# A change to a kernel

A Trainium2 kernel in raw Bass. Each change is traced through the code before it is run; then its result is given, and at the end why.

## The inputs

From the reference program:

~~~python
D_MODEL = 2048
BATCH = 1
SEQ = 256
DEPTH = 1
N_MIXERS = 2
GM_WIDTH = D_MODEL
GM_GROUPS = 8
GM_GROUP_DIM = GM_WIDTH // GM_GROUPS
GM_CHUNK = 128
NSA_HEAD_DIM = 128
NSA_HEADS = D_MODEL // NSA_HEAD_DIM
NSA_KV_HEADS = 4
NSA_GQA = NSA_HEADS // NSA_KV_HEADS
CMP_LEN = 32
CMP_STRIDE = 16
SEL_BLK = 64
SEL_TOPN = 16
SEL_LOCAL = 2
WINDOW = 512
Q_BLK = 128
FORCE = 1.0e4
NSA_Q_DIM = NSA_HEADS * NSA_HEAD_DIM
NSA_KV_DIM = NSA_KV_HEADS * NSA_HEAD_DIM
NSA_IN_DIM = NSA_Q_DIM + 6 * NSA_KV_DIM + 3 * NSA_HEADS
N_GROUPS = 4
EXP_PER_GROUP = 8
N_EXPERTS = N_GROUPS * EXP_PER_GROUP
TOP_K = 2
D_EXPERT = 512
MOE_BLK = 256
EPS = 1e-6
NEG = -1e30
kernel_name = "hybrid_gmlp_nsa_hmoe"
_drawn_inputs = setup_inputs
def setup_inputs(seed: int = 0) -> dict:
    key = jax.random.key(seed)
    keys = list(jax.random.split(key, 32))
    def nrm(shape, scale):
        return jax.random.normal(keys.pop(), shape, jnp.float32) * scale
    n_a = (DEPTH + N_MIXERS - 1) // N_MIXERS
    n_b = DEPTH // N_MIXERS
    Dh = NSA_HEAD_DIM
    return {
        "x": nrm((BATCH, SEQ, D_MODEL), 1.0),
        "norm_mix": 1.0 + nrm((DEPTH, D_MODEL), 0.02),
        "norm_ffn": 1.0 + nrm((DEPTH, D_MODEL), 0.02),
        "norm_final": 1.0 + nrm((D_MODEL,), 0.02),
        "a_w_in": nrm((n_a, D_MODEL, 2 * GM_WIDTH), D_MODEL ** -0.5),
        "a_ln_g": 1.0 + nrm((n_a, GM_WIDTH), 0.02),
        "a_ln_b": nrm((n_a, GM_WIDTH), 0.02),
        "a_w_s": nrm((n_a, GM_GROUPS, GM_CHUNK, GM_CHUNK), GM_CHUNK ** -0.5),
        "a_b_s": 1.0 + nrm((n_a, GM_GROUPS, GM_CHUNK), 0.02),
        "a_w_out": nrm((n_a, GM_WIDTH, D_MODEL), GM_WIDTH ** -0.5),
        "b_w_in": nrm((n_b, D_MODEL, NSA_IN_DIM), D_MODEL ** -0.5),
        "b_ck_pe": nrm((n_b, CMP_LEN, Dh), 0.1),
        "b_ck_w1": nrm((n_b, CMP_LEN * Dh, Dh), (CMP_LEN * Dh) ** -0.5),
        "b_ck_w2": nrm((n_b, Dh, Dh), Dh ** -0.5),
        "b_cv_pe": nrm((n_b, CMP_LEN, Dh), 0.1),
        "b_cv_w1": nrm((n_b, CMP_LEN * Dh, Dh), (CMP_LEN * Dh) ** -0.5),
        "b_cv_w2": nrm((n_b, Dh, Dh), Dh ** -0.5),
        "b_w_out": nrm((n_b, NSA_Q_DIM, D_MODEL), NSA_Q_DIM ** -0.5),
        "r_w_group": nrm((DEPTH, D_MODEL, N_GROUPS), D_MODEL ** -0.5),
        "r_b_group": nrm((DEPTH, N_GROUPS), 0.01),
        "r_w_exp": nrm((DEPTH, D_MODEL, N_EXPERTS), D_MODEL ** -0.5),
        "r_b_exp": nrm((DEPTH, N_EXPERTS), 0.01),
        "e_w_gate": nrm((DEPTH, N_EXPERTS, D_MODEL, D_EXPERT), D_MODEL ** -0.5),
        "e_w_up": nrm((DEPTH, N_EXPERTS, D_MODEL, D_EXPERT), D_MODEL ** -0.5),
        "e_w_down": nrm((DEPTH, N_EXPERTS, D_EXPERT, D_MODEL), D_EXPERT ** -0.5),
    }
def setup_inputs(seed=0):
    import zlib
    import numpy as np
    out = dict(_drawn_inputs(seed))
    spreads = {}
    factors = {'norm_final': 7.455,
     'a_ln_g': 20.812,
     'a_ln_b': 18.211,
     'a_b_s': 10.853,
     'r_b_group': 20.909,
     'r_b_exp': 16.46,
     'norm_ffn': 6.285}
    for name, (base, spread) in spreads.items():
        noise = np.random.default_rng([zlib.crc32(name.encode()), seed]).standard_normal(out[name].shape)
        drawn = base * np.exp(spread * noise) if base else spread * noise
        out[name] = jnp.asarray(drawn.astype(out[name].dtype))
    for name, factor in factors.items():
        out[name] = (out[name] * factor).astype(out[name].dtype)
    return out
~~~

## The kernel

This version passes the check below. Parts that the changes do not touch are left out, as marked.

~~~python
from contextlib import ExitStack
import concourse.bass as bass
from concourse import mybir
# ... lines 4 to 9 stand in the diff
AX_X = mybir.AxisListType.X
P = 128
EPS = 1e-6
CAP = 32
BIG = 1.0e30
def hybrid_layer(nc, x, norm_mix, norm_ffn, norm_final, w_in, ln_g, ln_b, w_s, b_s, w_out,
                 r_w_group, r_b_group, r_w_exp, r_b_exp, e_gate, e_up, e_down, out):
    _, T, D = x.shape
    NT = T // P
    KD = D // P
    NBLK = 512
    NB = D // NBLK
    GRP = w_s.shape[1]
    GD = D // GRP
    NGRP = r_w_group.shape[2]
    NEXP = r_w_exp.shape[2]
    EPG = NEXP // NGRP
    NR = NGRP + NEXP
    FE = e_gate.shape[3]
    FT = FE // P
    KC = 4
    HC = 8
    NQ = P // CAP
    MAXP = T // CAP
    NCH = 6
    NSLOT = 10
    IN_ACC = 9
    NCHUNK = NCH * NEXP
# ... lines 38 to 42 left out
    with ExitStack() as ctx:
        def sem(name):
            return ctx.enter_context(nc.semaphore(name))
        def sb(name, shape, dt=F32, stack=ctx):
            return stack.enter_context(nc.sbuf_tensor(name, shape, dt))
        slot = [sb(f"slot{i}", [P, 4096]) for i in range(5)]
        h = sb("h", [P, NT, D])
        ident = sb("ident", [P, P])
        before = sb("before", [P, P], BF16)
        ones_bf = sb("ones_bf", [P, P], BF16)
        iota_cap = sb("iota_cap", [P, CAP])
        arena = sb("arena", [P, 2944])
        def part(lo, hi, pattern=None, **sizes):
# ... lines 56 to 61 left out
        sel = part(1536, 1664, "p (a t c) -> p a t c", a=2, t=NT)
# ... lines 63 to 65 left out
        w_router = part(0, KD * NR, "p (k n) -> p k n", k=KD)
        rt = part(KD * NR, KD * NR + 10 * NT * NEXP, "p (i t e) -> p i t e", i=10, t=NT)
        square = (part(576, 1088), part(1088, 1600))
        h_T = part(1920, 2944, "p (k t) -> p k t", k=KC)
# ... lines 70 to 81 left out
        sumsq_h = sb("sumsq_h", [P, NT, NB])
        sumsq_o = sb("sumsq_o", [P, NT, NB])
        eps_col = sb("eps_col", [P, 1])
        iota_e = sb("iota_e", [P, NT, NEXP])
        mask = sb("mask", [P, NT, NEXP], BF16)
        rank_of = sb("rank_of", [P, NT, NEXP])
        weight_of = sb("weight_of", [P, NT, NEXP])
        count_f = sb("count_f", [P, NEXP])
        n_extra_i = sb("n_extra_i", [P, 1], I32)
        pass_e_i = sb("pass_e_i", [P, MAXX], I32)
# ... lines 92 to 105 stand in the diff
            ws_raw = sb("ws_raw", [P, GRP, P], F32, mixer)
            ws_T = sb("ws_T", [P, GRP, P], F32, mixer)
            xT_first = sb("xT_first", [P, 2, KD // 2, T], F32R, mixer)
            w_raw = sb("w_raw", [P, 4, 2, NBLK], F32, mixer)
            xT_second = sb("xT_second", [P, 2, KD // 2, T], F32R, mixer)
            w_hi = sb("w_hi", [P, 2, 2, NBLK], F32R, mixer)
            w_lo = sb("w_lo", [P, 2, 2, NBLK], F32R, mixer)
        slot += [sb(f"slot{i}", [P, 4096]) for i in range(5, NSLOT)]
# ... lines 114 to 117 left out
        def xT_part(part, k, n):
            half, k = (xT_first, xT_second)[k // (KD // 2)], k % (KD // 2)
            return half[:, part, k, :] if n == 1 else half[:, part, k:k + n, :]
        def xhi(k, n=1):
            return xT_part(0, k, n)
        def xlo(k, n=1):
            return xT_part(1, k, n)
        OUT = ctx.enter_context(nc.psum_tensor("scattered_out", [P, NB * NBLK], F32))
        bank = [OUT[:, i * NBLK:(i + 1) * NBLK] for i in range(4)]
        bank += [ctx.enter_context(nc.psum_tensor(f"bank{i}", [P, NBLK], F32)) for i in range(4, 8)]
        Z = [[bank[0], bank[1]], [bank[2], bank[3]]]
        X = bank[4:8]
        L = bank[6:8]
        R = bank[4]
        COUNTS = slice(128, 128 + NEXP)
        O = bank[0:4]
        XE, GU, TRX, Y = bank[4], bank[5], bank[6], bank[7]
        TRG = GU[:, 256:512]
        O_LAST = [XE, GU, TRX, Y]
        x_in = [sem(f"x_in{q}") for q in range(NB)]
        raw_in = [sem(f"raw_in{s}") for s in range(4)]
        chunk_in = [sem(f"chunk_in{s}") for s in range(NSLOT + 1)]
        last_in = sem("last_in")
        cols_in, cols_ps, cols_done, g_rows_in = sem("cols_in"), sem("cols_ps"), sem("cols_done"), sem("g_rows_in")
        ws_in, router_in, ln_in, final_in = sem("ws_in"), sem("router_in"), sem("ln_in"), sem("final_in")
        consts, ws_masked = sem("consts"), sem("ws_masked")
        xt_ps, xt_hi, xt_lo = sem("xt_ps"), sem("xt_hi"), sem("xt_lo")
        hi_done, lo_done, w_used = sem("hi_done"), sem("lo_done"), sem("w_used")
        v_ready, u_ready, y_done = sem("v_ready"), sem("u_ready"), sem("y_done")
        ln_step, ln_done, var_done, std_done = sem("ln_step"), sem("ln_done"), sem("var_done"), sem("std_done")
        wst_ps, wst_done = sem("wst_ps"), sem("wst_done")
        sv_ps, sv_done = sem("sv_ps"), sem("sv_done")
        yt_ps, yt_hi, yt_lo = sem("yt_ps"), sem("yt_hi"), sem("yt_lo")
        sumsq_x_done, rms_x_done, rstd_x_done = sem("sumsq_x_done"), sem("rms_x_done"), sem("rstd_x_done")
        h_done, sumsq_h_done = sem("h_done"), sem("sumsq_h_done")
        ht_ps, ht_act, ht_dve = sem("ht_ps"), sem("ht_act"), sem("ht_dve")
        router_w_ready, count_f_ready = sem("router_w_ready"), sem("count_f_ready")
        ssq_h_done, rms_h_done = sem("ssq_h_done"), sem("rms_h_done")
        logits_ps, mask_done, ranks_ps, exp_in, exp_done = (
            sem("logits_ps"), sem("mask_done"), sem("ranks_ps"), sem("exp_in"), sem("exp_done"))
        r_step, extra_ready, p_step, passes_ready = sem("r_step"), sem("extra_ready"), sem("p_step"), sem("passes_ready")
        w1_done, w2_done, weights_ready = sem("w1_done"), sem("w2_done"), sem("weights_ready")
        sel_ready, scat_ready, xe_ps, xe_ready = sem("sel_ready"), sem("scat_ready"), sem("xe_ps"), sem("xe_ready")
        xeT_ps, xeT_ready, scat_ps, scatT_ready = sem("xeT_ps"), sem("xeT_ready"), sem("scat_ps"), sem("scatT_ready")
        gu_half, gu_ps, gu_ready, tr_ps = sem("gu_half"), sem("gu_ps"), sem("gu_ready"), sem("tr_ps")
# ... lines 163 to 168 stand in the diff
        x_scattered, x_add, x_iota = sem("x_scattered"), sem("x_add"), sem("x_iota")
        acc_g_done, out_ready_act = sem("acc_g_done"), sem("out_ready_act")
        ssq_o_done, ssq_o_sum, rms_o_done, rstd_o_done, out_ready, out_stored = (
            sem("ssq_o_done"), sem("ssq_o_sum"), sem("rms_o_done"), sem("rstd_o_done"), sem("out_ready"), sem("out_stored"))
        def w_in_half(col, hc):
            return w_in[0, hc * 2 * P:(hc + 1) * 2 * P, bass.ds(col, NBLK)].rearrange("(j p) n -> p j n", p=P)
        def w_out_half(col, hc):
            return w_out[0, hc * 2 * P:(hc + 1) * 2 * P, col:col + NBLK].rearrange("(j p) n -> p j n", p=P)
        def expert_chunk(i):
            e, c = i // NCH, i % NCH
            if c < 4:
                w, a = (e_gate, e_up)[c % 2], c // 2
                return w[0, e, a * D // 2:(a + 1) * D // 2, :].rearrange("(p k) n -> p k n", k=8)
            return e_down[0, e, (c - 4) * 256:(c - 3) * 256, :].rearrange("(p b) n -> p b n", b=2)
        def chunk_at(i):
            if i < IN_ACC:
                return i, 0
            if i == IN_ACC:
                return NSLOT, 0
            if i == IN_ACC + 1:
                return NSLOT - 1, 0
            n = i - (IN_ACC + 2)
            return n % NSLOT, n // NSLOT + 1
        def chunk_tile(i):
            where = (slot + [acc[:, :, :].rearrange("p t d -> p (t d)")])[chunk_at(i)[0]]
            return where[:, :].rearrange("p (k n) -> p k n", k=8 if i % NCH < 4 else 2)
# ... lines 195 to 200 stand in the diff
                n_some = eng.value_load(n_extra_i[0:1, 0:1], min_val=1, max_val=MAXX)
                with eng.Fori(0, n_some) as i:
                    body(i)
                eng.nop()
            with eng.Else():
                eng.nop()
        def gather_columns(t, j):
            half = h[:, t, (j // 2) * D // 2:(j // 2 + 1) * D // 2].rearrange("q (p k) -> q p k", k=8)
            return half[:, :, (j % 2) * KC:(j % 2 + 1) * KC]
# ... lines 210 to 213 left out
        def _(sp):
            def load_half(src, n, hc, fresh=False):
                if not fresh:
                    sp.wait_ge(lo_done, HC * n + hc - 3)
                sp.dma_start(w_raw[:, hc % 4, :, :], src).then_inc(raw_in[hc % 4], 16)
            def load_chunk(i):
                sp.dma_start(chunk_tile(i), expert_chunk(i)).then_inc(chunk_in[chunk_at(i)[0]], 16)
            for q in range(NB):
                cols = slice(q * NBLK, (q + 1) * NBLK)
                sp.dma_start(h[:, :, cols], x[0, :, cols].rearrange("(t p) d -> p t d", p=P)).then_inc(x_in[q], 16)
                load_half(w_in_half(D, q), 0, q, fresh=True)
            for n in range(2 * NB):
# ... lines 226 to 230 left out
                if n == NB + 2:
                    sp.wait_ge(ln_done, NT * NB)
# ... lines 233 to 235 left out
            for n in range(NB):
                for hc in range(HC):
                    load_half(w_out_half(n * NBLK, hc), 2 * NB + n, hc)
                if n == 0:
                    sp.wait_ge(yt_ps, KD // 2)
                    load_chunk(5)
                if n == 1:
                    load_chunk(6)
            sp.wait_ge(w_used, 3 * NB * HC - HC // 2)
            load_chunk(7)
            sp.wait_ge(lo_done, 3 * NB * HC)
            load_chunk(8)
# ... lines 248 to 254 stand in the diff
                    load_chunk(i)
                else:
                    for b in range(2):
                        sp.dma_start(chunk_tile(i)[:, b, :], expert_chunk(i)[:, b, :]
                                     ).then_inc((chunk_in[chunk_at(i)[0]], last_in)[b], 16)
            sp.wait_ge(gu_ps, NEXP - 1)
            sp.dma_start(g_final, norm_final.rearrange("(a d) -> a d", a=1).partition_broadcast(P)).then_inc(final_in, 16)
            for t in range(NT):
                for j in range(2):
                    sp.wait_ge((out_ready, out_ready_act)[j], t + 1)
                    cols = slice(j * D // 2, (j + 1) * D // 2)
                    sp.dma_start(out[0, t * P:(t + 1) * P, cols], acc[:, t, cols]).then_inc(out_stored, 16)
            sp.wait_ge(out_stored, 16 * NT * 2)
        @block.gpsimd
        def _(pool):
# ... lines 270 to 274 left out
            pool.wait_ge(lo_done, HC // 2)
            pool.dma_start(ws_raw[:, :, :], w_s[0].rearrange("g t s -> t g s")).then_inc(ws_in, 16)
            pool.dma_start(w_router[:, :, 0:NGRP], r_w_group[0].rearrange("(k p) n -> p k n", p=P)).then_inc(router_in, 16)
            pool.dma_start(w_router[:, :, NGRP:NR], r_w_exp[0].rearrange("(k p) n -> p k n", p=P)).then_inc(router_in, 16)
            pool.dma_start(b_router[:, 0:NGRP], r_b_group.partition_broadcast(P)).then_inc(router_in, 16)
            pool.dma_start(b_router[:, NGRP:NR], r_b_exp.partition_broadcast(P)).then_inc(router_in, 16)
            pool.wait_ge(lo_done, HC)
# ... lines 282 to 286 left out
            pool.memset(ones_bf[:, :], 1.0).then_inc(consts, 1)
# ... lines 288 to 293 left out
            pool.tensor_tensor(w_router[:, :, :], w_router[:, :, :], g_ffn.unsqueeze(2).to_broadcast([P, KD, NR]),
                               ALU.mult).then_inc(router_w_ready, 1)
# ... lines 296 to 299 left out
            pool.tensor_tensor(w2, w1, e21, ALU.mult).then_inc(w2_done, 1)
            pool.tensor_tensor(hot1, hot1, w1.unsqueeze(2).to_broadcast([P, NT, NEXP]), ALU.mult).then_inc(w2_done, 1)
            pool.wait_ge(w2_done, 2)
            pool.tensor_tensor(hot2, hot2, w2.unsqueeze(2).to_broadcast([P, NT, NEXP]), ALU.mult).then_inc(w2_done, 1)
            pool.wait_ge(w2_done, 3)
            pool.tensor_tensor(weight_of[:, :, :], hot1, hot2, ALU.add).then_inc(weights_ready, 1)
            steps = [1]
            def then_step(ins):
                ins.then_inc(p_step, 1)
                steps[0] += 1
                pool.wait_ge(p_step, steps[0])
# ... lines 311 to 325 left out
            for t in range(NT):
                for j in range(NB):
                    cols = slice(j * NBLK, (j + 1) * NBLK)
                    pool.wait_ge(acc_done, LAST_ADDS + NB * t + j + 1)
                    pool.tensor_tensor(h[:, t, cols], acc[:, t, cols], g_final[:, cols], ALU.mult).then_inc(acc_g_done, 1)
        IDENT_READY, ALL_CONSTS = 2, 6
        @block.scalar
        def _(act):
            act.dma_start(col_rows[0:KD, :], norm_mix.rearrange("a (k p) -> (a k) p", p=P)).then_inc(cols_in, 16)
            act.dma_start(col_rows[KD:2 * KD, :], norm_ffn.rearrange("a (k p) -> (a k) p", p=P)).then_inc(cols_in, 16)
            act.dma_start(col_rows[2 * KD:2 * KD + GRP, :], b_s[0]).then_inc(cols_in, 16)
            def hi_half(n, hc, fresh=False):
                if not fresh:
                    act.wait_ge(w_used, HC * n + hc - 1)
                act.wait_ge(raw_in[hc % 4], 16 * (2 * n + hc // 4 + 1))
                act.copy(w_hi[:, hc % 2, :, :], w_raw[:, hc % 4, :, :]).then_inc(hi_done, 1)
            def gelu_block(n, parity, dst, done):
                act.wait_ge(w_used, HC * (n + 1))
# ... lines 344 to 346 left out
            def square_x(t):
                act.activation(v[:, t, :], h[:, t, :], ACT.Square, accum_out=ssq_x[:, t:t + 1]).then_inc(sumsq_x_done, 1)
            hi_half(0, 0, fresh=True)
            act.wait_ge(cols_ps, 1)
            act.copy(cols_T[:, :], Z[0][0][:, 0:2 * KD + GRP]).then_inc(cols_done, 1)
# ... lines 352 to 415 left out
            def yT_hi(i):
                act.wait_ge(w_used, HC * (2 * NB - 1) + i + 1)
# ... lines 418 to 420 left out
            for hc in range(2, HC):
# ... lines 422 to 424 left out
            hi_half(n, 0)
            hi_half(n, 1)
            act.wait_ge(y_done, NT * 2)
            gelu_block(n - 1, 1, lambda t: u[:, 1, t, :], u_ready)
            for hc in range(2, HC):
                hi_half(n, hc)
                if hc == 2:
# ... lines 432 to 442 stand in the diff
            for b in range(NB - 1):
                n = 2 * NB + 1 + b
                for hc in range(HC):
                    hi_half(n, hc)
                    if hc == 2:
# ... lines 448 to 455 stand in the diff
            for i in range(2):
                act.wait_ge(exp_in, i + 1)
                act.activation((g_exp, e21)[i], (g_shifted, d21)[i], ACT.Exp).then_inc(exp_done, 1)
            act.activation(unused[:, 2:3], eps_col[:, :], ACT.Silu)
            def copy_xe(e):
                act.wait_ge(xe_ps, e + 1)
                if e:
                    act.wait_ge(xeT_ps, e)
                act.copy(xe, XE[:, :]).then_inc(xe_ready, 1)
            def copy_scatT(e):
# ... lines 466 to 468 left out
                act.copy(scatT[:, e % 2, :, :], XE[:, 0:NT * P].rearrange("p (a t) -> p a t", a=NT)).then_inc(scatT_ready, 1)
            def copy_gu(e):
                act.wait_ge(gu_ps, e + 1)
                act.copy(gu, GU[:, 0:256]).then_inc(gu_ready, 1)
# ... lines 473 to 476 left out
            def copy_y(e):
# ... lines 478 to 480 left out
                act.copy(y_sb, Y[:, :]).then_inc(y_ready, 1)
# ... lines 482 to 494 left out
            def extra_pass(i):
                e = act.value_load(pass_e_i[0:1, bass.ds(i, 1)], min_val=0, max_val=NEXP - 1)
                act.wait_ge(x_xe_ps, i + 1)
                act.copy(xe, XE[:, :]).then_inc(x_xe, 1)
                act.wait_ge(x_scat_ps, i + 1)
                act.copy(scatT[:, 0, :, :], XE[:, 0:NT * P].rearrange("p (a t) -> p a t", a=NT)).then_inc(x_scatT, 1)
# ... lines 501 to 506 left out
                act.wait_ge(x_used, XUSED * i + 2 * KD + 1)
                act.copy(gu, GU[:, 0:256]).then_inc(x_gu, 1)
# ... lines 509 to 511 left out
                for m in range(FT * NB):
                    f, j = m // NB, m % NB
                    act.wait_ge(x_used, XUSED * i + 2 * KD + m + 1)
# ... lines 515 to 517 left out
                act.copy(y_sb, Y[:, :]).then_inc(x_y, 1)
# ... lines 519 to 522 left out
            def square_out(t, j):
                act.wait_ge(acc_done, LAST_ADDS + NB * t + j + 1)
                act.activation(out_square[:, t * D + j * NBLK:t * D + (j + 1) * NBLK], acc[:, t, j * NBLK:(j + 1) * NBLK],
                               ACT.Square, accum_out=sumsq_o[:, t, j:j + 1]).then_inc(ssq_o_done, 1)
# ... lines 527 to 542 left out
        def _(dve):
            dve.sem_inc(x_add, 1)
            def lo_half(n, hc):
                dve.wait_ge(hi_done, HC * n + hc + 1)
                dve.tensor_tensor(w_lo[:, hc % 2, :, :], w_raw[:, hc % 4, :, :],
                                  w_hi[:, hc % 2, :, :].bitcast(F32), ALU.subtract).then_inc(lo_done, 1)
# ... lines 549 to 585 left out
            def norm_v(i):
                t, b = i % NT, i // NT
                cols = slice(b * NBLK, (b + 1) * NBLK)
                dve.scalar_tensor_tensor(out=v[:, t, cols], in0=v[:, t, cols], scalar=v_mean_var[:, t, 0:1],
                                         in1=g_ln[:, cols], op0=ALU.subtract, op1=ALU.mult).then_inc(ln_step, 1)
                dve.wait_ge(ln_step, NT * NB + 2 + i)
                dve.scalar_tensor_tensor(out=v[:, t, cols], in0=v[:, t, cols], scalar=rstd_v[:, t:t + 1],
                                         in1=b_ln[:, cols], op0=ALU.mult, op1=ALU.add).then_inc(ln_done, 1)
# ... lines 594 to 597 left out
            def gate_v(b):
                for t in range(NT):
                    dve.wait_ge(u_ready, NT * b + t + 1)
                    dve.wait_ge(sv_done, NT * (b + 1))
                    cols = slice(b * NBLK, (b + 1) * NBLK)
                    dve.tensor_tensor(v[:, t, cols], u[:, b % 2, t, :], v[:, t, cols], ALU.mult).then_inc(y_done, 1)
# ... lines 604 to 610 left out
            def yT_lo(i):
                dve.wait_ge(yt_hi, i + 1)
                dve.tensor_tensor(xlo(2 * i, 2), X[i % 4][:, :].rearrange("p (k t) -> p k t", k=2),
                                  xhi(2 * i, 2).bitcast(F32), ALU.subtract).then_inc(yt_lo, 1)
# ... lines 615 to 628 left out
            def hT_second(b):
                dve.wait_ge(ht_ps, 2 * b + 2)
                dve.tensor_copy(h_T[:, 2:4, :], X[1][:, :].rearrange("p (k t) -> p k t", k=2)
                                ).then_inc(ht_dve, 1)
            def add_x(b):
                dve.wait_ge(w_used, HC * (2 * NB + b + 1))
                for t in range(NT):
                    cols = slice(b * NBLK, (b + 1) * NBLK)
                    dve.tensor_tensor(h[:, t, cols], Z[b % 2][t][:, :], h[:, t, cols], ALU.add).then_inc(h_done, 1)
            for b in range(NB - 1):
                n = 2 * NB + 1 + b
                for hc in range(HC):
                    lo_half(n, hc)
                    if hc == 1:
# ... lines 643 to 650 stand in the diff
            steps = [0]
            def then_step(ins):
                ins.then_inc(r_step, 1)
                steps[0] += 1
                dve.wait_ge(r_step, steps[0])
            def bc(ap, n):
                return ap.unsqueeze(2).to_broadcast([P, NT, n])
            def first_of(onehot, values, best, n, scratch):
                then_step(dve.tensor_tensor(scratch, values, bc(best, n), ALU.is_equal))
                then_step(dve.scalar_tensor_tensor(out=scratch, in0=scratch, scalar=-1000.0, in1=iota_e[:, :, 0:n],
                                                   op0=ALU.mult, op1=ALU.add))
                then_step(dve.tensor_reduce(column, scratch, AX_X, ALU.min))
                then_step(dve.tensor_tensor(onehot, scratch, bc(column, n), ALU.is_equal))
            then_step(dve.reciprocal(rstd_h, rms_h))
            dve.wait_ge(consts, ALL_CONSTS)
            for t in range(NT):
                dve.wait_ge(logits_ps, t + 1)
                ins = dve.scalar_tensor_tensor(out=lg[:, t, :], in0=L[t][:, 0:NR],
                                               scalar=rstd_h[:, t:t + 1], in1=b_router[:, :],
                                               op0=ALU.mult, op1=ALU.add)
                ins.then_inc(r_step, 1)
                steps[0] += 1
# ... lines 673 to 709 stand in the diff
                    dve.wait_ge(scat_ps, e)
                for t in range(NT):
                    ins = dve.tensor_scalar(scat[:, t, :, :], iota_cap[:, :].unsqueeze(1).to_broadcast([P, NQ, CAP]),
                                            rank_of[:, t, e:e + 1], weight_of[:, t, e:e + 1], ALU.is_equal, ALU.mult)
                ins.then_inc(scat_ready, 1)
            g_of = g_rows[:, :, :].rearrange("p a (b k) -> p k (a b)", k=KC).unsqueeze(3).to_broadcast([P, KC, NQ, CAP])
            def scale_xeT(e):
                dve.wait_ge(xeT_ps, e + 1)
                dve.tensor_tensor(xeT[:, :, :, :], TRX[:, :].rearrange("p (b j c) -> p b j c", b=KC, j=NQ), g_of,
                                  ALU.mult).then_inc(xeT_ready, 1)
# ... lines 720 to 724 left out
            def add_out(e, t):
                dve.wait_ge(scattered, NT * e + t + 1)
                dve.tensor_tensor(acc[:, t, :], OUT[:, :], (acc if e else h)[:, t, :], ALU.add).then_inc(acc_done, 1)
# ... lines 728 to 760 left out
            def extra_pass(i):
# ... lines 762 to 774 left out
                dve.tensor_tensor(xeT[:, :, :, :], TRX[:, :].rearrange("p (b j c) -> p b j c", b=KC, j=NQ), g_of,
                                  ALU.mult).then_inc(x_xeT, 1)
# ... lines 777 to 780 left out
                for t in range(NT):
                    dve.wait_ge(x_scattered, NT * i + t + 1)
                    dve.tensor_tensor(acc[:, t, :], OUT[:, :], acc[:, t, :], ALU.add).then_inc(x_add, 1)
# ... lines 784 to 787 left out
            def last_add(t, j):
                dve.wait_ge(scattered, NT * (NEXP - 1) + NB * t + j + 1)
                cols = slice(j * NBLK, (j + 1) * NBLK)
                dve.tensor_tensor(acc[:, t, cols], (O, O_LAST)[t][j][:, :], acc[:, t, cols], ALU.add).then_inc(acc_done, 1)
            def scale_out(t):
                dve.wait_ge(ssq_o_done, NB * (t + 1))
                dve.tensor_reduce(ssq_o[:, t:t + 1], sumsq_o[:, t, :], AX_X, ALU.add).then_inc(ssq_o_sum, 1)
# ... lines 795 to 806 left out
        @block.tensor
        def _(pe):
            pe.wait_ge(consts, IDENT_READY)
            def transpose_x(k):
                pe.wait_ge(x_in[k * P // NBLK], 16)
                if k >= 4:
                    pe.wait_ge(xt_lo, k - 3)
# ... lines 814 to 821 stand in the diff
                        if ready is not None:
                            ready(k)
                        for t in range(NT):
                            toks = slice(t * P, (t + 1) * P)
                            for part, (a, b) in enumerate(((xhi, w_hi), (xhi, w_lo), (xlo, w_hi))):
                                ins = pe.matmul(Z[parity][t][:, :], a(k)[:, toks], b[:, hc % 2, j, :],
                                                start=(k == 0 and part == 0), stop=(k == KD - 1 and part == 2))
# ... lines 829 to 834 stand in the diff
            pe.transpose(Z[0][0][:, 0:2 * KD + GRP], col_rows[:, :], ident[0:2 * KD + GRP, 0:2 * KD + GRP]
                         ).then_inc(cols_ps, 1)
            pe.wait_ge(cols_done, 1)
            def next_x(hc):
                for k in (2 * hc + 4, 2 * hc + 5):
                    if k < KD:
                        transpose_x(k)
            column_block(0, 0, lambda k: pe.wait_ge(xt_lo, k + 1), next_x)
            column_block(1, 1)
            pe.wait_ge(ws_masked, 1)
            pe.wait_ge(xt_lo, KD)
# ... lines 846 to 866 left out
            def transpose_y(i):
# ... lines 868 to 870 left out
                else:
                    pe.wait_ge(yt_lo, i - 3)
# ... lines 873 to 879 left out
            def transpose_h(b):
                pe.wait_ge(h_done, NT * (b + 1))
                pe.wait_ge(yt_lo, KD // 2)
                if b:
                    pe.wait_ge(ht_act, b)
                    pe.wait_ge(ht_dve, b)
                for i in range(2):
                    for j in range(2):
                        k = 4 * b + 2 * i + j
                        for t in range(NT):
                            ins = pe.transpose(X[i][:, j * T + t * P:j * T + (t + 1) * P],
                                               h[:, t, k * P:(k + 1) * P], ident[:, :])
                    ins.then_inc(ht_ps, 1)
            def logits(b):
                if b == 0:
                    pe.wait_ge(router_w_ready, 1)
                pe.wait_ge(ht_act, b + 1)
                pe.wait_ge(ht_dve, b + 1)
                for t in range(NT):
                    for k in range(4 * b, 4 * b + 4):
                        ins = pe.matmul(L[t][:, 0:NR], h_T[:, k - 4 * b, t * P:(t + 1) * P], w_router[:, k, :],
                                        start=(k == 0), stop=(k == KD - 1))
                    if b == NB - 1:
                        ins.then_inc(logits_ps, 1)
            for b in range(NB):
                def midway(hc):
                    if b == 0 and hc in (1, 2):
                        transpose_y(HC - 2 + hc - 1)
                    if b and hc == 3:
                        transpose_h(b - 1)
                    if b and hc == 6:
                        logits(b - 1)
                if b < 2:
# ... lines 913 to 933 stand in the diff
                ins.then_inc(xe_ps, 1)
            def transpose_xe(e):
                pe.wait_ge(xe_ready, e + 1)
                if e:
                    pe.wait_ge(xeT_ready, e)
                for b in range(KC):
                    ins = pe.transpose(TRX[:, b * P:(b + 1) * P], xe.rearrange("p (c k) -> p k c", k=KC)[:, b, :],
                                       ident[:, :])
# ... lines 942 to 946 left out
            def gate_up(e):
                pe.wait_ge(xeT_ready, e + 1)
                if e:
                    pe.wait_ge(hT_ready, e)
                for a in range(2):
                    tiles = [chunk_tile(NCH * e + 2 * a), chunk_tile(NCH * e + 2 * a + 1)]
                    wait_chunk(pe, NCH * e + 2 * a)
                    wait_chunk(pe, NCH * e + 2 * a + 1)
                    for k in range(8):
                        for c in range(NQ):
# ... lines 957 to 962 stand in the diff
                for b in range(2):
                    ins = pe.transpose(TRG[:, b * P:(b + 1) * P], gu.rearrange("p (c b) -> p b c", b=2)[:, b, :],
                                       ident[:, :])
                ins.then_inc(tr_ps, 1)
            def down(e):
                pe.wait_ge(hT_ready, e + 1)
                if e:
                    pe.wait_ge(y_ready, e)
                for c in range(2):
                    i = NCH * e + 4 + c
# ... lines 973 to 1086 left out
~~~

## The check

Each version is built for the chip and then run in the instruction-level simulator with its race detector on. The run must end, and the outputs must be finite and agree with the reference within bounds. A version can fail by a data race, a semaphore race, a deadlock, NaN or inf, wrong values, a read of memory that it has not written, or a refusal by the build. The simulator fills memory that was never written with NaN and refuses most reads of bytes that still belong to an earlier tile.

## Change 1, to the kernel above

~~~diff
--- before.py
+++ after.py
@@ -4,6 +4,7 @@
 F32 = mybir.dt.float32
 F32R = mybir.dt.float32r
 I32 = mybir.dt.int32
+U32 = mybir.dt.uint32
 BF16 = mybir.dt.bfloat16
 ALU = mybir.AluOpType
 ACT = mybir.ActivationFunctionType
@@ -92,14 +93,16 @@
         pass_rank = sb("pass_rank", [P, MAXX])
         pass_t = sb("pass_t", [P, MAXX])
         lg = sb("lg", [P, NT, NR])
-        rc = sb("rc", [P, 9, NT])
+        rc = sb("rc", [P, 7, NT])
         rx = sb("rx", [P, 4, NEXP])
         rstd_x, rms_x, ssq_x, rstd_v, std_v = (rows[:, i, :] for i in range(5))
         rstd_h, rms_h, ssq_h, rstd_o, rms_o, ssq_o = (rows[:, i, :] for i in range(5, 11))
-        (g_max, g_sum, m1, m2, d21, e21, w1, w2, column) = (rc[:, i, :] for i in range(9))
+        (g_max, g_sum, d21, e21, w1, w2, column) = (rc[:, i, :] for i in range(7))
         group_hot, g_shifted, g_exp, g_scratch = (rt[:, i, :, 0:NGRP] for i in range(4))
-        masked, masked2, hot1, hot2, off, e_scratch = (rt[:, i, :, :] for i in range(4, 10))
+        masked, hot1, hot2, off = (rt[:, i, :, :] for i in range(4, 8))
         iota_pass = sb("iota_pass", [P, CAP])
+        top = sb("top", [P, NT, 8])
+        top_at = sb("top_at", [P, NT, 8], U32)
         with ExitStack() as mixer:
             v = sb("v", [P, NT, D], F32, mixer)
             u = sb("u", [P, 2, NT, NBLK], F32, mixer)
@@ -163,6 +166,8 @@
         silu_ready, hT_ready = sem("silu_ready"), sem("hT_ready")
         y_half, y_ps, y_ready = sem("y_half"), sem("y_ps"), sem("y_ready")
         scattered, acc_done = sem("scattered"), sem("acc_done")
+        z_first, sel_first, gu_quarter = sem("z_first"), sem("sel_first"), sem("gu_quarter")
+        first_part = [sem(f"first_part{i}") for i in range(2)]
         x_sel, x_xe_ps, x_xe, x_xeT_ps, x_xeT = sem("x_sel"), sem("x_xe_ps"), sem("x_xe"), sem("x_xeT_ps"), sem("x_xeT")
         x_scat_ps, x_scatT, x_in_piece, x_used = sem("x_scat_ps"), sem("x_scatT"), sem("x_in_piece"), sem("x_used")
         x_gu, x_tr_ps, x_silu, x_hT, x_y = sem("x_gu"), sem("x_tr_ps"), sem("x_silu"), sem("x_hT"), sem("x_y")
@@ -195,6 +200,8 @@
         def wait_chunk(pe, i):
             s, before_it = chunk_at(i)
             pe.wait_ge(chunk_in[s], 16 * (before_it + 1))
+            if i in (IN_ACC + 2, IN_ACC + 3):
+                pe.wait_ge(first_part[i - IN_ACC - 2], 16)
         def extra_passes(eng, body):
             n = eng.value_load(n_extra_i[0:1, 0:1], min_val=0, max_val=MAXX)
             with eng.If(n > 0):
@@ -248,7 +255,17 @@
             sp.wait_ge(w_used, 3 * NB * HC)
             load_chunk(9)
             load_chunk(10)
-            for i in range(IN_ACC + 2, NCHUNK):
+            sp.wait_ge(gu_quarter, 1)
+            for i in (IN_ACC + 2, IN_ACC + 3):
+                half = 1 if i % NCH >= 4 else 4
+                sp.dma_start(chunk_tile(i)[:, 0:half, :], expert_chunk(i)[:, 0:half, :]
+                             ).then_inc(first_part[i - IN_ACC - 2], 16)
+            sp.wait_ge(gu_half, 1)
+            for i in (IN_ACC + 2, IN_ACC + 3):
+                half = 1 if i % NCH >= 4 else 4
+                sp.dma_start(chunk_tile(i)[:, half:2 * half, :], expert_chunk(i)[:, half:2 * half, :]
+                             ).then_inc(chunk_in[chunk_at(i)[0]], 16)
+            for i in range(IN_ACC + 4, NCHUNK):
                 e, c = divmod(i - NSLOT - (1 if i < IN_ACC + 1 + NSLOT else 0), NCH)
                 sp.wait_ge((gu_half, gu_half, gu_ps, gu_ps, y_half, y_ps)[c], e + 1)
                 if i < NCHUNK - 1:
@@ -432,11 +449,13 @@
                     act.activation(unused[:, 0:1], eps_col[:, :], ACT.Sqrt)
                 if hc in (3, 4):
                     yT_hi(HC - 2 + hc - 3)
+            def sumsq_h_of(t, b):
+                act.wait_ge(h_done, NT * b + t + 1)
+                act.activation(square[t], h[:, t, b * NBLK:(b + 1) * NBLK], ACT.Square,
+                               accum_out=sumsq_h[:, t, b:b + 1]).then_inc(sumsq_h_done, 1)
             def sumsq_block(b):
                 for t in range(NT):
-                    act.wait_ge(h_done, NT * b + t + 1)
-                    act.activation(square[t], h[:, t, b * NBLK:(b + 1) * NBLK], ACT.Square,
-                                   accum_out=sumsq_h[:, t, b:b + 1]).then_inc(sumsq_h_done, 1)
+                    sumsq_h_of(t, b)
             def hT_first(b):
                 act.wait_ge(ht_ps, 2 * b + 1)
                 act.copy(h_T[:, 0:2, :], X[0][:, :].rearrange("p (k t) -> p k t", k=2)).then_inc(ht_act, 1)
@@ -448,8 +467,10 @@
                         sumsq_block(b)
                     if hc == 5:
                         hT_first(b)
-            sumsq_block(NB - 1)
-            hT_first(NB - 1)
+            sumsq_h_of(0, NB - 1)
+            act.wait_ge(ht_ps, 2 * (NB - 1) + 1)
+            act.copy(h_T[:, :, 0:P], X[0][:, :].rearrange("p (k t) -> p k t", k=KC)).then_inc(ht_act, 1)
+            sumsq_h_of(1, NB - 1)
             act.wait_ge(ssq_h_done, 1)
             act.activation(rms_h, ssq_h, ACT.Sqrt, scale=1.0 / D, bias=eps_col[:, :]).then_inc(rms_h_done, 1)
             act.activation(unused[:, 1:2], eps_col[:, :], ACT.Exp)
@@ -643,8 +664,15 @@
                         add_x(b)
                     if hc == 5:
                         hT_second(b)
-            add_x(NB - 1)
-            hT_second(NB - 1)
+            for t in range(NT):
+                cols = slice((NB - 1) * NBLK, NB * NBLK)
+                if t == 0:
+                    dve.wait_ge(z_first, 1)
+                else:
+                    dve.wait_ge(w_used, 3 * NB * HC)
+                dve.tensor_tensor(h[:, t, cols], Z[(NB - 1) % 2][t][:, :], h[:, t, cols], ALU.add).then_inc(h_done, 1)
+            dve.wait_ge(ht_ps, 2 * NB)
+            dve.tensor_copy(h_T[:, :, P:2 * P], X[1][:, :].rearrange("p (k t) -> p k t", k=KC)).then_inc(ht_dve, 1)
             dve.wait_ge(sumsq_h_done, NT * NB)
             dve.tensor_reduce(ssq_h, sumsq_h[:, :, :], AX_X, ALU.add).then_inc(ssq_h_done, 1)
             dve.wait_ge(rms_h_done, 1)
@@ -673,37 +701,51 @@
             dve.wait_ge(r_step, steps[0])
             lg_g, lg_e = lg[:, :, 0:NGRP], lg[:, :, NGRP:NR]
             then_step(dve.tensor_reduce(g_max, lg_g, AX_X, ALU.max))
-            dve.tensor_tensor(g_shifted, lg_g, bc(g_max, NGRP), ALU.subtract).then_inc(exp_in, 1)
             first_of(group_hot, lg_g, g_max, NGRP, g_scratch)
             then_step(dve.tensor_scalar(group_hot, group_hot, BIG, -BIG, ALU.mult, ALU.add))
             then_step(dve.tensor_tensor(masked.rearrange("p a (g e) -> p a g e", g=NGRP),
                                         lg_e.rearrange("p a (g e) -> p a g e", g=NGRP),
                                         group_hot.unsqueeze(3).to_broadcast([P, NT, NGRP, EPG]), ALU.add))
-            then_step(dve.tensor_reduce(m1, masked, AX_X, ALU.max))
-            first_of(hot1, masked, m1, NEXP, e_scratch)
-            then_step(dve.scalar_tensor_tensor(out=masked2, in0=hot1, scalar=-2 * BIG, in1=masked,
-                                               op0=ALU.mult, op1=ALU.add))
-            then_step(dve.tensor_reduce(m2, masked2, AX_X, ALU.max))
-            dve.tensor_tensor(d21, m2, m1, ALU.subtract).then_inc(exp_in, 1)
-            first_of(hot2, masked2, m2, NEXP, e_scratch)
+            for t in range(NT):
+                dve.max(top[:, t, :], masked[:, t, :]).then_inc(r_step, 1)
+            for t in range(NT):
+                dve.wait_ge(r_step, steps[0] + t + 1)
+                dve.max_index(top_at[:, t, :], top[:, t, :], masked[:, t, :]).then_inc(r_step, 1)
+            steps[0] += 2 * NT
+            dve.wait_ge(r_step, steps[0])
+            for i, hot in enumerate((hot1, hot2)):
+                dve.tensor_tensor(hot, iota_e[:, :, :], top_at[:, :, i:i + 1].to_broadcast([P, NT, NEXP]), ALU.is_equal
+                                  ).then_inc(r_step, 1)
+            steps[0] += 2
+            dve.wait_ge(r_step, steps[0])
             dve.tensor_tensor(mask[:, :, :], hot1, hot2, ALU.add).then_inc(mask_done, 1)
+            dve.wait_ge(mask_done, 1)
+            dve.tensor_scalar(off, mask[:, :, :], -1000.0, 1000.0, ALU.mult, ALU.add).then_inc(r_step, 1)
+            dve.tensor_tensor(g_shifted, lg_g, bc(g_max, NGRP), ALU.subtract).then_inc(exp_in, 1)
+            dve.tensor_tensor(d21, top[:, :, 1], top[:, :, 0], ALU.subtract).then_inc(exp_in, 1)
+            steps[0] += 1
+            dve.wait_ge(r_step, steps[0])
+            dve.wait_ge(ranks_ps, 1)
+            then_step(dve.tensor_tensor(rank_of[:, :, :], off, R[:, 0:NT * NEXP].rearrange("p (a e) -> p a e", a=NT),
+                                        ALU.add))
+            def select_tokens(e):
+                for t in range(NT):
+                    ins = dve.tensor_scalar(sel[:, e % 2, t, :], iota_cap[:, :], rank_of[:, t, e:e + 1],
+                                            rstd_h[:, t:t + 1], ALU.is_equal, ALU.mult)
+                    if e == 0 and t == 0:
+                        ins.then_inc(sel_first, 1)
+                ins.then_inc(sel_ready, 1)
+            select_tokens(0)
             dve.wait_ge(exp_done, 2)
             then_step(dve.tensor_reduce(g_sum, g_exp, AX_X, ALU.add))
             then_step(dve.scalar_tensor_tensor(out=w1, in0=e21, scalar=1.0, in1=g_sum, op0=ALU.add, op1=ALU.mult))
             dve.reciprocal(w1, w1).then_inc(w1_done, 1)
-            dve.wait_ge(mask_done, 1)
-            then_step(dve.tensor_scalar(off, mask[:, :, :], -1000.0, 1000.0, ALU.mult, ALU.add))
-            dve.wait_ge(ranks_ps, 1)
             dve.tensor_copy(count_f[:, :], R[:, COUNTS]).then_inc(count_f_ready, 1)
-            then_step(dve.tensor_tensor(rank_of[:, :, :], off, R[:, 0:NT * NEXP].rearrange("p (a e) -> p a e", a=NT),
-                                        ALU.add))
             def choose(e):
                 if e > 1:
                     dve.wait_ge(xe_ps, e - 1)
-                for t in range(NT):
-                    ins = dve.tensor_scalar(sel[:, e % 2, t, :], iota_cap[:, :], rank_of[:, t, e:e + 1],
-                                            rstd_h[:, t:t + 1], ALU.is_equal, ALU.mult)
-                ins.then_inc(sel_ready, 1)
+                if e:
+                    select_tokens(e)
                 if e == 0:
                     dve.wait_ge(weights_ready, 1)
                 else:
@@ -814,8 +856,19 @@
                 for t in range(NT):
                     ins = pe.transpose(X[k % 4][:, t * P:(t + 1) * P], h[:, t, k * P:(k + 1) * P], ident[:, :])
                 ins.then_inc(xt_ps, 1)
-            def column_block(n, parity, ready=None, midway=None):
-                for hc in range(HC):
+            def split_matmuls(n, parity):
+                hc = HC - 1
+                pe.wait_ge(lo_done, HC * n + hc + 1)
+                for t in range(NT):
+                    toks = slice(t * P, (t + 1) * P)
+                    for j in range(2):
+                        k = 2 * hc + j
+                        for part, (a, b) in enumerate(((xhi, w_hi), (xhi, w_lo), (xlo, w_hi))):
+                            ins = pe.matmul(Z[parity][t][:, :], a(k)[:, toks], b[:, hc % 2, j, :],
+                                            start=False, stop=(k == KD - 1 and part == 2))
+                    ins.then_inc((z_first, w_used)[t], 1)
+            def column_block(n, parity, ready=None, midway=None, last=False):
+                for hc in range(HC - 1 if last else HC):
                     pe.wait_ge(lo_done, HC * n + hc + 1)
                     for j in range(2):
                         k = 2 * hc + j
@@ -829,6 +882,8 @@
                     ins.then_inc(w_used, 1)
                     if midway is not None:
                         midway(hc)
+                if last:
+                    split_matmuls(n, parity)
             for k in range(4):
                 transpose_x(k)
             pe.wait_ge(cols_in, 16 * 3)
@@ -913,21 +968,43 @@
                     pe.wait_ge(u_ready, NT * (b + 3))
                 else:
                     pe.wait_ge(h_done, NT * (b - 1))
-                column_block(2 * NB + b, b % 2, (lambda k: pe.wait_ge(yt_lo, k // 2 + 1)) if b == 0 else None, midway)
-            transpose_h(NB - 1)
-            logits(NB - 1)
+                column_block(2 * NB + b, b % 2, (lambda k: pe.wait_ge(yt_lo, k // 2 + 1)) if b == 0 else None, midway,
+                             last=(b == NB - 1))
+            def keep_busy(n):
+                for _ in range(n):
+                    pe.matmul(Z[0][0][:, :], ones_bf[:, :], h[:, 0, 0:NBLK // 2].bitcast(BF16), start=True, stop=True)
             pe.wait_ge(consts, ALL_CONSTS)
+            pe.wait_ge(ht_act, NB - 1)
+            pe.wait_ge(ht_dve, NB - 1)
+            for t in range(NT):
+                pe.wait_ge(h_done, NT * (NB - 1) + t + 1)
+                for k in range(KC):
+                    ins = pe.transpose(X[t][:, k * P:(k + 1) * P],
+                                       h[:, t, ((NB - 1) * KC + k) * P:((NB - 1) * KC + k + 1) * P], ident[:, :])
+                ins.then_inc(ht_ps, 1)
+            for t in range(NT):
+                pe.wait_ge((ht_act, ht_dve)[t], NB)
+                for k in range(KC):
+                    ins = pe.matmul(L[t][:, 0:NR], h_T[:, k, t * P:(t + 1) * P], w_router[:, (NB - 1) * KC + k, :],
+                                    start=False, stop=(k == KC - 1))
+                ins.then_inc(logits_ps, 1)
+            keep_busy(14)
             pe.wait_ge(mask_done, 1)
             pe.matmul(R[:, 0:NEXP], before[:, :], mask[:, 0, :], start=True, stop=True)
             pe.matmul(R[:, NEXP:2 * NEXP], ones_bf[:, :], mask[:, 0, :], start=True, stop=False)
             pe.matmul(R[:, NEXP:2 * NEXP], before[:, :], mask[:, 1, :], start=False, stop=True)
             pe.matmul(R[:, COUNTS], ones_bf[:, :], mask[:, 0, :], start=True, stop=False)
             pe.matmul(R[:, COUNTS], ones_bf[:, :], mask[:, 1, :], start=False, stop=True).then_inc(ranks_ps, 1)
+            keep_busy(3)
             def gather(e):
-                pe.wait_ge(sel_ready, e + 1)
-                if e:
+                if e == 0:
+                    pe.wait_ge(sel_first, 1)
+                else:
+                    pe.wait_ge(sel_ready, e + 1)
                     pe.wait_ge(scatT_ready, e)
                 for t in range(NT):
+                    if e == 0 and t == 1:
+                        pe.wait_ge(sel_ready, 1)
                     for j in range(NB):
                         ins = pe.matmul(XE[j * CAP:(j + 1) * CAP, :], sel[:, e % 2, t, :], gather_columns(t, j),
                                         start=(t == 0), stop=(t == NT - 1))
@@ -957,6 +1034,8 @@
                             ins = pe.matmul(GU[c * CAP:(c + 1) * CAP, 0:256], xeT[:, k % KC, 2 * a + k // KC, :],
                                             tiles[c // 2][:, k, (c % 2) * 256:(c % 2 + 1) * 256],
                                             start=(a == 0 and k == 0), stop=(a == 1 and k == 7))
+                        if e == 0 and a == 0 and k == 3:
+                            ins.then_inc(gu_quarter, 1)
                     ins.then_inc((gu_half, gu_ps)[a], 1)
             def transpose_gu(e):
                 pe.wait_ge(gu_ready, e + 1)
~~~

### Trace

1. Hunks in order.
   - `U32` is added.
   - `rc` goes from 9 to 7 rows. `m1`, `m2`, `masked2` and `e_scratch` go. `top` and `top_at` [P,2,8] are new.
   - Semaphores `z_first`, `sel_first`, `gu_quarter` and `first_part[0..1]` are new.
   - `wait_chunk` adds a wait for chunks 11 and 12, and SP loads those two in halves.
   - ACT takes the last block's square per t and copies X[0] into `h_T[:, :, 0:P]`.
   - DVE adds the last block per t and copies X[1] into `h_T[:, :, P:2P]`.
   - The router uses `max`/`max_index`. `rank_of` and `select_tokens(0)` move ahead of the weight work.
   - PE gets `split_matmuls`, per-token transposes and logits, `keep_busy` on bank 0, an earlier `gather(0)` and a `gu_quarter` increment.

2. Rows. `rc` unpacks 7 names from range(7). `rt` slots 0..3 hold group data and slots 4..7 hold `masked`, `hot1`, `hot2` and `off`, inside the ten slots. `rt` spans columns 576..1216 and `sel` spans 1536..1664, so an earlier `sel` write misses `rt`. `sel` does meet `square[1]` (1088..1600). That square finishes before `sumsq_h_done` reaches 8, which DVE awaits before the router. Ordered.

3. Chunk halves. Chunk 11 has c=5, slot 0, `before_it` 1 and half=1, so 2048 elements. Chunk 12 has c=0, slot 1 and half=4, so 4*512=2048 elements. The old slots 0 and 1 held chunks 0 and 1, read by `gate_up(0)` a=0. `gu_quarter` fires after k=3, when elements 0..2047 of both have been read. The second halves wait for `gu_half` 1, after k=7. `chunk_in` reaches 32 through one 16 per slot, and `first_part` reaches 16, each DMA on its own count. The general loop resumes at i=13: 13-11=2, `gu_ps` 1, as the old formula gave. Nothing is lost.

4. Split block, n=11, parity 1. Units hc 0..6 bring `w_used` to 95. t=0 ends with `z_first`=1 and t=1 with `w_used`=96. DVE reads Z[1][0] (bank 2) while PE writes Z[1][1] (bank 3), two different banks. SP's loads of chunks 9 and 10 still wait for 96, which is the last matmul of the column blocks. The dropped `midway(7)` had no action at b=3. `start=False` is right, since k=0 opened both groups.

5. Last transposes and logits. Before them `ht_ps`=6 and `ht_act`=`ht_dve`=3. PE waits for 3 and 3, then `h_done` 7 and 8, and writes banks 4 and 5. `ht_ps` 7 releases ACT and 8 releases DVE. Could the new column split of `h_T` overwrite data that `logits(2)` still reads? Those matmuls precede the transposes on PE, and matmuls complete in program order, so `ht_ps` 7 covers them. DVE's older write of rows 2:4 is covered by PE's `ht_dve` 3 wait. Logits wait for 4 each and continue banks 6 and 7 with `start=False`. Their bits were set by blocks 0..2 and no start on those banks intervenes. No cycle appears: ACT needs `h_done` 7, then `ht_ps` 7, then `h_done` 8, and all come from DVE's adds and PE's work.

6. `keep_busy` writes Z[0][0], bank 0. DVE last read it in `add_x(2)`, and `h_done` 8 covers that. The moving operand is 256 fp32 values seen as 512 bf16, within the 512 limit. What do the low halves hold? They are effectively arbitrary 16-bit patterns, about one in 256 with all exponent bits set, so bank 0 gets NaN or inf. No printed line reads that result as data. `OUT` covers bank 0, and the scatter body is left out, so its start flag cannot be confirmed here. Whether a nonfinite scratch result alone is refused is open. This is a real secondary risk.

7. Router. `max` writes 8 values per t. `max_index` waits for `steps[0]+t+1`, the matching increment, and both masks wait for the full count. `top[:, :, 1] - top[:, :, 0]` is the old m2-m1. The `off` wait covers its own increment. `mask_done` is waited on before `off` reads `mask`. `exp_in` reaches 1 and 2 with `g_shifted` before `d21`. The counts agree.

8. Moved ranks. The rank matmuls write `R[:, 0:64]` and `R[:, COUNTS]` (columns 128..159), then raise `ranks_ps`. DVE now runs `rank_of` from R, `select_tokens(0)` with `sel_first` and `sel_ready`, `dve.wait_ge(exp_done, 2)`, `g_sum`, `w1`, the reciprocal, and only then `dve.tensor_copy(count_f[:, :], R[:, COUNTS])`. Before the change this copy stood ahead of `rank_of`, hence ahead of `sel_ready`.

9. Who may write those columns meanwhile? `R = bank[4]` and `XE, ... = bank[4], ...`, the same PSUM bank. `gather(0)` waits for `sel_first` 1, then issues `pe.matmul(XE[j * CAP:(j + 1) * CAP, :], ..., start=(t == 0), ...)` for j=0..3, covering all 128 partitions and 512 columns, COUNTS included. `sel_first` is raised by the first DVE selection, before the `exp_done` wait and the copy. `sel_ready` 1 before t=1 also precedes the copy.

10. Does anything else close that gap? `keep_busy(3)` has no wait. `gather` tests neither `count_f_ready` nor `weights_ready`. The call site of `gather(0)` is in left-out lines, so a wait there is unseen, though its own new `sel_first` wait is meant to start it early. The copy stands behind two exponentials on ACT and several chained DVE operations, so the PE writes fall before or during the read. The Trainium skill's PSUM page treats a TensorE write and a VectorE read on one bank and quadrant as a collision, and asks for a semaphore guard by bank. The guard that ordered this read has been removed in effect. If unflagged, the copy would also take gathered activations as expert counts.

11. Weighing. The unordered read of bank 4 against `gather(0)` is the firm finding, present on every schedule unless an unseen line intervenes. Nonfinite scratch in bank 0 comes earlier in time, but no output is shown to depend on it. The chunk halves, split block and logits hold. The forecast is a data race between the `count_f` copy and the first gather.

Verdict before the run: it fails with a data race (chance of passing: 8 in 100).

### Result

The version produced NaN or inf.

~~~text
NonfiniteError: h has 136 nan elements, 0.20751953125%
~~~

## Trying a fix

Step 6 found it: 136 at 0.20751953125% means 65536 elements, `keep_busy`'s 128 by 512 bf16 view of `h`; 32768 low halves over 256 predict 128. It needs finite operands: `ones_bf`. Steps 8 to 10's `COUNTS` overwrite needs `count_f` copied before `sel_first`.

~~~diff
--- before.py
+++ after.py
@@ -727,4 +727,5 @@
             dve.wait_ge(r_step, steps[0])
             dve.wait_ge(ranks_ps, 1)
+            dve.tensor_copy(count_f[:, :], R[:, COUNTS]).then_inc(count_f_ready, 1)
             then_step(dve.tensor_tensor(rank_of[:, :, :], off, R[:, 0:NT * NEXP].rearrange("p (a e) -> p a e", a=NT),
                                         ALU.add))
@@ -741,5 +742,4 @@
             then_step(dve.scalar_tensor_tensor(out=w1, in0=e21, scalar=1.0, in1=g_sum, op0=ALU.add, op1=ALU.mult))
             dve.reciprocal(w1, w1).then_inc(w1_done, 1)
-            dve.tensor_copy(count_f[:, :], R[:, COUNTS]).then_inc(count_f_ready, 1)
             def choose(e):
                 if e > 1:
@@ -972,6 +972,6 @@
                              last=(b == NB - 1))
             def keep_busy(n):
-                for _ in range(n):
-                    pe.matmul(Z[0][0][:, :], ones_bf[:, :], h[:, 0, 0:NBLK // 2].bitcast(BF16), start=True, stop=True)
+                for _ in range(n * NBLK // P):
+                    pe.matmul(Z[0][0][:, 0:P], ones_bf[:, :], ones_bf[:, :], start=True, stop=True)
             pe.wait_ge(consts, ALL_CONSTS)
             pe.wait_ge(ht_act, NB - 1)
~~~

The filler now multiplies ones written before `ALL_CONSTS`; every sum is 128, and four 128-column matmuls replace each 512-column one. The `count_f` copy precedes `rank_of` again, so `sel_first` follows its read of bank 4. No semaphore total changes. The remaining risk lies in the unseen scatter body and Pool lines, and in any fault the first stop hid, such as the dtype handling around `max_index`; the ordering traced elsewhere holds. Chance of passing: 84 in 100.

The patched version passed the check.

The run confirms that finite operands clear the refusal. It did not test the `count_f` move alone, so that hunk's need is not proven; the patched version was not run on a chip. The filler stays, writing 128 columns of bank 0 in place of 512, so this is a cure. Given up is the late place of the copy, which again stands before `rank_of` and `select_tokens(0)`. The try's word "needs" is too strong: a wait for `count_f_ready` in `gather(0)` before its first matmul would also order the read, with the copy left late.

## Why change 1 failed

The deciding rule is that a nonfinite matmul operand is refused even when the product is scratch. It comes from the message, which counts bad elements in the operand and not in bank 0. Before the change the printed PE lines read `h` as fp32, so the low halves of its words were not taken as numbers.

On a chip, harm is unlikely. The product goes only to bank 0, and no printed line uses it as data. By the Trainium skill's PSUM page, a later `start=True` matmul overwrites it. The scatter's flag is not printed, but a scatter that accumulated there would also add the patched version's finite scratch. A chip was not run.

The trace in hindsight. Step 6 found the cause and let it go. It asked only who reads "that result" and left open "Whether a nonfinite scratch result alone is refused". The matmul's input was already nonfinite, and the stated check lists "NaN or inf" among the failures without confining it to the outputs. Step 11 then ranked this below the race, although, as the step itself says, it comes earlier.

The race of steps 8 to 10 follows from the printed lines unless a left-out line makes PE wait before `gather(0)`, but no run reached a verdict on it. The patched version puts the `count_f` copy back before `rank_of`. DVE then reads `COUNTS` before its first selection raises `sel_first`, as the original read it before `sel_ready`, and that pair is ordered whichever way the left-out call site is written.

To carry over. When a matmul reads fp32 data through a bf16 bitcast, treat the low halves as arbitrary bits that can be NaN or inf, and judge the operand itself even if the product is discarded.
